# A change to a kernel

A Trainium2 kernel in raw Bass. Each change is traced through the code before it is run; then its result is given, and at the end why.

## The inputs

From the reference program:

~~~python
D_MODEL = 1024
BATCH = 1
SEQ = 256
DEPTH = 2
DEC_BATCH = 8
DEC_SEQ = 1
PAST_LEN = 256
PAGE_SIZE = 128
N_A_LAYERS = DEPTH // 2
N_B_LAYERS = DEPTH - N_A_LAYERS
N_DENSE = (DEPTH + 1) // 2
N_MOE = DEPTH // 2
GLA_HEADS = 4
GLA_KEY_DIM = D_MODEL // 2
GLA_VAL_DIM = D_MODEL
GLA_DK = GLA_KEY_DIM // GLA_HEADS
GLA_DV = GLA_VAL_DIM // GLA_HEADS
GLA_GATE_RANK = 16
GLA_GATE_NORM = 16.0
GLA_CHUNK = 64
GLA_IN_DIM = 2 * GLA_KEY_DIM + 2 * GLA_VAL_DIM + GLA_GATE_RANK
SB_HEADS = 16
SB_HEAD_DIM = D_MODEL // SB_HEADS
SB_QBLOCK = 128
SB_BIAS_INIT = -7.0
D_FF = 2816
N_EXPERTS = 8
TOP_K = 2
D_FF_EXPERT = 3584
EPS = 1e-6
kernel_name = "yoco_gla_stickbreaking_adaln_decoder_step"
~~~

The reference program's inputs, by name, type and shape:

~~~text
x_prompt: float32 [1, 256, 1024]
x_sample: float32 [8, 1, 1024]
cache_k: float32 [20, 128, 16, 64]
cache_v: float32 [20, 128, 16, 64]
state_gla: float32 [1, 8, 4, 128, 256]
page_table: int32 [8, 2]
c_prompt: float32 [1, 1024]
c_sample: float32 [8, 1024]
ada_w: float32 [2, 1024, 6144]
ada_b: float32 [2, 6144]
norm_mix: float32 [2, 1024]
norm_ffn: float32 [2, 1024]
gla_w_in: float32 [1, 1024, 3088]
gla_w_gate2: float32 [1, 16, 512]
gla_b_gate: float32 [1, 512]
gla_norm: float32 [1, 256]
gla_w_out: float32 [1, 1024, 1024]
kv_norm: float32 [1024]
kv_ada_w: float32 [1024, 2048]
kv_ada_b: float32 [2048]
kv_w: float32 [1024, 2048]
sb_w_q: float32 [1, 1024, 1024]
sb_b: float32 [1, 16]
sb_w_out: float32 [1, 1024, 1024]
ffn_w_gate_up: float32 [1, 1024, 5632]
ffn_w_down: float32 [1, 2816, 1024]
moe_w_router: float32 [1, 1024, 8]
moe_b_router: float32 [1, 8]
moe_w_gate_up: float32 [1, 8, 1024, 7168]
moe_w_down: float32 [1, 8, 3584, 1024]
final_norm: float32 [1024]
final_ada_w: float32 [1024, 2048]
final_ada_b: float32 [2048]
~~~

## The kernel

This version passes the check below. Parts that the changes do not touch are left out, as marked.

~~~python
from contextlib import ExitStack
import concourse.bass as bass
from concourse import mybir
ALU = mybir.AluOpType
ACT = mybir.ActivationFunctionType
AX = mybir.AxisListType
F32 = mybir.dt.float32
F32R = mybir.dt.float32r
U32 = mybir.dt.uint32
I32 = mybir.dt.int32
P = 128
D = 1024
KC = D // P
# ... lines 14 to 27 left out
FF, FE, NE = 2816, 3584, 8
# ... lines 29 to 39 left out
CAP = 96
ROUNDS = 3
OUT = D // (ROUNDS + 1)
ROUNDS_AT = (3, 3, 2, 3, 3, 3, 3, 2)
CAP_AT = [STRIP * r for r in ROUNDS_AT]
LIGHT = [p for p in range(len(ROUNDS_AT)) if ROUNDS_AT[p] == 2]
# ... lines 46 to 62 left out
FIRST_OF = [PART_OF.index(part) for part in PART_OF]
# ... lines 64 to 83 left out
    SLOT_AT.append(SLOT_AT[TILE_AT[STAYS[tile]]] if tile in STAYS else (SLOT_AT[-1] + 1) % RING if SLOT_AT else 0)
    BEFORE.append(max((n for n, s in enumerate(SLOT_AT[:-1]) if s == SLOT_AT[-1]), default=None))
BASE = SLOT_AT[-1] + 1
OLD_SLOTS = [(BASE + j) % RING for j in range(RING)]
LAST_IN = [max(n for n, s in enumerate(SLOT_AT) if s == slot) for slot in OLD_SLOTS]
HALVES = ((0, 512), (2048, 384))
HALF_TILES = 4
UP_TILES = 4 * HALF_TILES
DOWN_CHUNKS = (4, 4, 4, 4, 3, 3, 3, 3)
PER_E = UP_TILES + len(DOWN_CHUNKS)
EARLY_TILE = ("ada", 30)
# ... lines 95 to 101 stand in the diff
SPLIT = [t for t in STREAM if t[0] not in ("k_cache", "v_cache", "ada")]
UNIT_AT = {t: 4 * n for n, t in enumerate(SPLIT)}
LATE = [UNIT_AT[kind, 0] + m for kind in ("gla_in", "gla_out", "sb_out") for m in range(AHEAD)]
NU = 4 * len(SPLIT)
BLOCKS = ([("gla_in", i) for i in range(24)] + [("gla_out", i) for i in range(8)] + [("ffn_up", i) for i in range(44)]
          + [("ffn_down", i) for i in range(8)] + [("sb_q", i) for i in range(8)] + [("kv", i) for i in range(16)]
          + [("sb_out", i) for i in range(8)])
BLOCK_AT = {k: n for n, k in enumerate(BLOCKS)}
BY_ACT = ("gla_in", "kv", "sb_q")
NEVER = -1.0e30
ELSEWHERE = 1000.0
# ... lines 113 to 122 left out
def build(nc, A, O, cap=CAP):
    y_prompt, y_sample, k_prompt, v_prompt, gla_prompt, k_sample, v_sample, gla_sample = O
    ctx = ExitStack()
    with ctx:
# ... lines 127 to 156 left out
        before = sb("before", [P, P])
# ... lines 158 to 166 left out
        psum = ctx.enter_context(nc.psum_tensor("psum", [P, 8 * 512], F32))
        pb = [psum[:, i * 512:(i + 1) * 512] for i in range(8)]
        stages = ctx.enter_context(ExitStack())
        def st_sb(stage, name, shape, dt=F32):
            return stage.enter_context(nc.sbuf_tensor(name, shape, dt))
# ... lines 172 to 281 left out
        place = st_sb(over_h_tok, "place", [CAP, 2, TP])
        over_h_tok.close()
        h_tok = st_sb(stage, "h_tok", [P, TT, D])
        place_s = st_sb(stage, "place_s", [CAP, NE, NB])
        slot_m = st_sb(stage, "slot_m", [P, NE, TT])
        slot_no = st_sb(stage, "slot_no", [P, CAP])
        token_r = st_sb(stage, "token_r", [P, TT, 2], F32R)
        row_from = st_sb(stage, "row_from", [P, NE], U32)
        x_tok = st_sb(stage, "x_tok", [P, 2, D])
        e_ring += [st_sb(stage, "e_ring2", [P, TILE])] + [ring[slot] for slot in OLD_SLOTS]
        gathered = ExitStack()
        routing = ExitStack()
        picks = st_sb(routing, "picks", [P, NE * TT, CAP], F32R)
        routing.close()
        row_bc = st_sb(gathered, "row_bc", [P, 3, D])
        xe_rows = st_sb(gathered, "xe_rows", [CAP, D])
        xe = st_sb(gathered, "xe", [P, KC, CAP])
        at = st_sb(gathered, "at", [P, FEC, CAP])
        silu_e = st_sb(gathered, "silu_e", [P, ROUNDS * 512])
# ... lines 301 to 307 stand in the diff
        gathered.close()
# ... lines 309 to 315 stand in the diff
        gated = st_sb(stage, "gated", [P, 2, T])
        act_m = st_sb(stage, "act_m", [P, FEC, T])
        ytok = st_sb(stage, "ytok", [P, TT, D])
        stage.close()
        def sel(b):
            return ident[0:NB, b:b + 1].to_broadcast([NB, P])
        S = {}
        def named(*names):
            for n in names:
                S[n] = sem(n)
        named("consts", "c_zero", "small_loaded", "c_loaded", "x_loaded", "vec_turned", "vec_kept",
# ... lines 327 to 329 left out
              "hh_ready", "hsh_ready", "hsl_ready", "hl_ready", "kept_act", "kept_dve", "silu_done", "act_step", "dve_step",
              "r_done", "r_kept", "out_gates", "gate_done", "log_sig", "args_ready", "exps_ready", "decayed",
              "scores_done", "scores_kept",
              "v_turned", "v_kept", "o_done", "o_scaled", "o_root", "o_rstd", "u_done", "state_ready", "kvs_turned", "kvs_kept", "k_rows_ready",
              "q_pad_ready", "outer_done", "o_turned", "o_gated", "o_hi", "os_scaled", "os_turned",
              "s_updated", *(f"s0_moved{b}" for b in range(NB)),
              "os_done", "state_stored", "act_ready", "act_hi_ready", "kv_turned",
              "kv_kept", "kv_stored", "qs_turned", "qs_kept", "q_stored", *(f"q_row{i}_loaded" for i in range(Q_ROWS)),
              "att_consts", "bias_ready", "z_s_ready",
              "prod0_ready", "prod1_ready", "z_done", "soft_ready",
              "l_ready", "rc_done", "p_exp", "pv_done", "abs_s", "soft_s", "l_s", "rcs_done", "args_s",
# ... lines 341 to 347 stand in the diff
              "pair_done", "pair_silu", "pair_kept", "gated_ready", "down_done", "down_kept", "experts_done",
              "y_turned", "y_kept", "y_stored")
        for general, sparse in (("gateT_done", "once_turned"),
                             ("gateT_kept", "once_kept"),
                             ("gbc_done", "last_gains"),
                             ("gate_half_done", "y_g_kept"),
                             ("pair_done", "x_final"),
                             ("pair_silu", "root_final"),
                             ("pair_kept", "y_final"),
                             ("gated_ready", "back_turned"),
                             ("down_done", "ss_s"),
# ... lines 359 to 365 left out
        for early, late in (("c_loaded", "e_ring0_loaded"), ("x_loaded", "e_ring1_loaded"), ("vec_turned", "e_ring2_loaded")):
            S[late] = S[early]
# ... lines 368 to 388 left out
        def unit(v, kind, n, ks=4):
            k, c = {"ffn_down": (ks, P)}.get(kind, (KC, P))
# ... lines 391 to 412 left out
        def expert_cols(j, k, lo, n):
            width = 4 * HALVES[j // (2 * HALF_TILES)][1] if j < UP_TILES else D
            return e_ring[j % E_RING][:, k * width + lo:k * width + lo + n]
# ... lines 416 to 429 left out
        def _(eng):
# ... lines 431 to 433 left out
            def load(j, expert):
                i = j % PER_E
                if i < UP_TILES:
                    lo, width = HALVES[i // (2 * HALF_TILES)]
# ... lines 438 to 440 left out
                    src = up[expert, k * P:(k + n) * P, c:c + 4 * width]
                else:
                    n = DOWN_CHUNKS[i - UP_TILES]
                    lo = sum(DOWN_CHUNKS[:i - UP_TILES]) * P
                    width = OUT
                    src = down[expert, lo:lo + n * P, :]
                return (e_ring[j % E_RING][:, 0:n * 4 * width].rearrange("p (k c) -> p k c", k=n),
# ... lines 448 to 512 left out
        def _(eng):
# ... lines 514 to 595 left out
            for t, outs in ((0, (k_prompt, v_prompt)), (1, (k_prompt, v_prompt)), (2, (k_sample, v_sample))):
                for s, o in enumerate(outs):
# ... lines 598 to 626 left out
        def _(eng):
# ... lines 628 to 650 left out
            def ada_strips(i, half):
                whole = len(ADA_PARTS[PART_OF[i]]) > 1
                for g in range(STRIPS):
                    at = half * STRIPS + g
                    k = 2 * (i - FIRST_OF[i]) + half if whole else at
                    last = eng.matmul(part_bank(i)[g * STRIP:(g + 1) * STRIP, :], c_pad[:, k, :],
                                      cols8(slot("ada", i))[:, at, :], start=half == 0 and i == FIRST_OF[i],
                                      stop=half == 1 and i == LAST_OF[i], skip_group_check=True)
# ... lines 659 to 726 left out
            def project(kind, n_tiles, m, first=0, then=None):
                for i in range(first, n_tiles):
                    for js in ((0, 1, 2), (3,)) if i == 0 and m in (IN_FFN, IN_Q) else ((0,), (1,), (2,), (3,)):
# ... lines 730 to 732 left out
                        for k in range(KC):
                            if i == 0 and 0 in js:
                                if k == 0 and m in SHORT_IN:
                                    eng.wait_ge(S["hsl_ready"], SHORT_IN.index(m) + 1)
# ... lines 737 to 831 left out
            def outputs_s(b):
# ... lines 833 to 836 left out
                for g in range(GH):
                    last = eng.matmul(pb[4][g * STRIP:(g + 1) * STRIP, 0:DV], q_pad[:, g, b * STRIP:(b + 1) * STRIP],
                                      s0[b][:, g, :], start=b == 0, stop=b == NB - 1, skip_group_check=True)
# ... lines 840 to 848 left out
            project("gla_in", 6, IN_GLA, first=1, then=lambda i: i in AFTER_IN and AFTER_IN[i][0](*AFTER_IN[i][1:]))
# ... lines 850 to 881 left out
            for i in range(11):
# ... lines 883 to 885 left out
                project("ffn_up", i + 1, IN_FFN, first=i, then=behind_up)
# ... lines 887 to 925 left out
            def z_products(g):
# ... lines 927 to 930 left out
                for a in range(2):
                    eng.matmul(to[a][:, 0:384], sixty_fourth[:], bias_r[:, 2 * g + a:2 * g + a + 1].to_broadcast([P, 384]),
                               start=True, stop=False, skip_group_check=True)
                for a in range(2):
                    eng.matmul(to[a][:, 0:256].rearrange("p (s t) -> p s t", s=2), ident_r[:],
                               never[:].unsqueeze(1).to_broadcast([P, 2, P]), start=False, stop=False, skip_group_check=True)
                for n, (s, t) in enumerate(((0, 0), (1, 1), (0, 1))):
                    for a in range(2):
                        last = eng.matmul(to[a][:, n * P:(n + 1) * P], kvq[heads[a], g, s * P:(s + 1) * P],
                                          kvq[heads[a], 16 + g, t * P:(t + 1) * P], start=False, stop=True,
                                          skip_group_check=True)
                last.then_inc(S["z_done"], 1)
            def later_sums(g):
                eng.wait_ge(S["l_ready"], g + 1)
                lg = l_buf[:, g % 2, :, :]
                for a in range(2):
                    eng.matmul(pb[2 * (g % 2) + a][:, 0:384], neg_after[:], lg[:, a, :], start=False, stop=False,
                               skip_group_check=True)
                for a in range(2):
                    last = eng.matmul(pb[2 * (g % 2) + a][:, 256:384], neg_ones[:], lg[:, a, P:2 * P], start=False, stop=True,
                                      skip_group_check=True)
                last.then_inc(S["rc_done"], 1)
            def values(g):
# ... lines 954 to 958 left out
                for n, (s, t) in enumerate(((0, 0), (0, 1), (1, 1))):
                    for a in range(2):
                        last = eng.matmul(to[a][:, t * P:(t + 1) * P], kvtok[:, s, v[a]], pg[:, a, (0, 2, 1)[n] * P:((0, 2, 1)[n] + 1) * P],
                                          start=s == 0, stop=s == t, skip_group_check=True)
                last.then_inc(S["pv_done"], 1)
            def values_s(i):
# ... lines 965 to 969 left out
                for page in range(PAGES):
                    for g in range(STRIPS):
                        a, odd = g % 2, g // 2
                        lo = (odd * 2 + page) * D + a * 512
                        last = eng.matmul(pb[5][g * STRIP:(g + 1) * STRIP, :], zs[:, page, 2 * i + odd, :], vt[:, lo:lo + 512],
                                          start=page == 0, stop=page == PAGES - 1, skip_group_check=True)
                        if page == PAGES - 1:
                            last.then_inc(S["opv_done"], 1)
            def own_rows(i, done):
                eng.wait_ge(S["own_ready"], i + 1)
                eng.wait_ge(S["hl_ready"], IN_SB_OUT * KC + done)
                for j in range(4):
                    last = eng.matmul(rows_s.rearrange("p (a j) b -> p a j b", a=2)[:, :, j, 2 * i:2 * i + 2],
                                      own_v.rearrange("p h d -> p (h d)")[:, j * P:(j + 1) * P],
                                      sel_own.rearrange("p (a o) -> p a o", a=2), start=True, stop=True, skip_group_check=True)
# ... lines 985 to 993 left out
            for g in range(G + 1):
# ... lines 995 to 1007 left out
                if g == 1:
                    eng.wait_ge(S["l_s"], 1)
                    neg = pb[5][:, 0:P].rearrange("p (b h) -> p b h", b=NB), pb[5][:, P:2 * P].rearrange("p (b h) -> p b h", b=NB)
                    eng.matmul(neg[0], neg_after[:], ls[:, 0, :, :], start=True, stop=False, skip_group_check=True)
                    eng.matmul(neg[0], neg_ones[:], ls[:, 1, :, :], start=False, stop=True, skip_group_check=True)
                    eng.matmul(neg[1], neg_after[:], ls[:, 1, :, :], start=True, stop=True, skip_group_check=True).then_inc(S["rcs_done"], 1)
# ... lines 1014 to 1055 left out
            def find(e, bank):
                for t in range(TT):
                    last = eng.matmul(bank[0:CAP, 2 * e:2 * e + 2], picks[0:TOK[t], e * TT + t, :], token_r[0:TOK[t], t, :],
# ... lines 1059 to 1069 left out
            ada_turn(31)
            eng.wait_ge(S["most_ready"], 1)
            busiest = eng.value_load(most[0:1, 0:1], min_val=0, max_val=T)
            with eng.If(busiest <= cap):
                eng.wait_ge(S["last_gains"], 1)
                for n, row in enumerate((mod[:, GATE[FFN1]:GATE[FFN1] + KC, 0], gain[:, FINAL, :, 0],
                                         mod[:, SHIFT[FINAL]:SHIFT[FINAL] + KC, 0])):
                    last = eng.transpose(pb[2][0:KC, n * P:(n + 1) * P], row, ident[:])
                last.then_inc(S["once_turned"], 1)
                def turn_rows(bank0, n):
                    for a in range(2):
                        for k in range(4):
                            last = eng.transpose(pb[bank0 + a][:, k * CAP:k * CAP + n], xe_rows[0:n, (4 * a + k) * P:(4 * a + k + 1) * P],
                                                 ident[0:n, 0:n])
                        last.then_inc(S["xe_turned"], 1)
                def up_rounds(outs, tokens, j, k, width, first, stop):
                    pieces = expert_cols(j, k, 0, 4 * width).rearrange("p (c s i) -> p c s i", c=4, s=4)
                    for r in range(len(outs)):
                        for s in range(4):
                            last = eng.matmul(outs[r][s * STRIP:(s + 1) * STRIP, :].rearrange("p (c i) -> p c i", c=4),
                                              tokens[:, r * STRIP:(r + 1) * STRIP], pieces[:, :, s, :], start=first, stop=stop,
                                              skip_group_check=True)
                    return last
                def rounds(outs, tokens, j, k, width, first, stop, opens):
                    for r in range(ROUNDS):
                        start = first and r in opens
                        w, rest = expert_cols(j, k, r * width, width), expert_cols(j, k, ROUNDS * width, width)
                        for g in range(ROUNDS):
                            strip = slice(g * STRIP, (g + 1) * STRIP)
                            eng.matmul(outs[r][strip, :], tokens[:, strip], w, start=start, stop=stop, skip_group_check=True)
                        last = eng.matmul(outs[r][CAP:P, :], tokens[:, r * STRIP:(r + 1) * STRIP], rest, start=start, stop=stop,
                                          skip_group_check=True)
                    return last
                def light_rounds(outs, tokens, j, k, width, first, stop):
                    for r in range(2):
                        for s in range(4):
                            w = expert_cols(j, k, (2 * r + s // 2) * width, width)
                            last = eng.matmul(outs[r][s * STRIP:(s + 1) * STRIP, :], tokens[:, s % 2 * STRIP:(s % 2 + 1) * STRIP], w,
                                              start=first and r == 0, stop=stop, skip_group_check=True)
                    return last
                def down_outs(e):
                    return [psum[:, Y_BANKS[e] * 512 + r * OUT:Y_BANKS[e] * 512 + (r + 1) * OUT] for r in range(ROUNDS_AT[e])]
# ... lines 1112 to 1120 left out
                def find_weights():
                    eng.wait_ge(S["gates_kept"], 1)
                    for e in range(NE):
                        for t in range(TT):
                            n = TOK[t]
                            last = eng.matmul(pb[5][0:CAP, e:e + 1], picks[0:n, e * TT + t, :].bitcast(F32), gate_tok[0:n, t, e:e + 1],
                                              start=t == 0, stop=t == TT - 1)
                    last.then_inc(S["weights_found"], 1)
                def spread_row(n):
                    if n == 0:
                        eng.wait_ge(S["weights_kept"], 1)
                    else:
                        eng.wait_ge(S["row_kept"], n)
                    for k in range(KC):
# ... lines 1135 to 1156 stand in the diff
                    eng.wait_ge(S["y_e_kept"], NE + 1)
                    for k in range(KC):
                        last = eng.matmul(pb[3][:, k * NB:(k + 1) * NB], y_e[0:n, k * P:(k + 1) * P], place_s[0:n, NE - 1, :],
                                          start=True, stop=True)
# ... lines 1161 to 1167 stand in the diff
                                          y_g[0:n, c * 512:(c + 1) * 512], start=True, stop=True)
                    last.then_inc(S["back_turned"], 1)
                turn_x()
                eng.wait_ge(S["expert_rows"], 16)
                turn_rows(6, CAP_AT[0])
                eng.wait_ge(S["once_kept"], 5)
                for e in range(NE):
                    eng.wait_ge(S["xe_act_kept"], e + 1)
                    eng.wait_ge(S["xe_dve_kept"], e + 1)
# ... lines 1177 to 1182 stand in the diff
                                eng.wait_ge(S["gate_up_kept"], 2 * e + half)
                            if tile == 0 and s == 1 and e + half == 0:
                                eng.wait_ge(S["rows_placed"], 6)
                            expert_landed(eng, e, j)
                            width = HALVES[half][1]
                            outs = [pb[ROUNDS_AT[e] * s + r][:, 0:width] for r in range(ROUNDS_AT[e])]
                            for n in range(2):
                                k = 2 * tile + n
                                last = up_rounds(outs, xe[:, k, :], j, n, width, k == 0, k == KC - 1)
                        else:
                            i = j - UP_TILES
                            if i in (0, 4):
# ... lines 1195 to 1202 stand in the diff
                                if e in LIGHT:
                                    last = light_rounds(down_outs(e), at[:, c, :], j, k, OUT, c == 0, c == FEC - 1)
# ... lines 1205 to 1210 stand in the diff
                        if e == LIGHT[0] and j == WEIGHTS_AT:
# ... lines 1212 to 1221 stand in the diff
                eng.wait_ge(S["ss_s"], 1)
                eng.matmul(pb[4][:, 0:NB], ones[:], squares_s[:], start=True, stop=True).then_inc(S["sum_s"], 1)
                eng.wait_ge(S["hs_final"], 1)
                for k in range(KC):
                    last = eng.transpose(pb[5 + k // 4][0:NB, k % 4 * P:(k % 4 + 1) * P], h[:, k, TP:T], ident[:])
                last.then_inc(S["hs_turned"], 1)
            with eng.Else():
                eng.wait_ge(S["expert_rows"], 16)
                eng.wait_ge(S["down_kept"], 1)
                for t in range(TT):
                    n = TOK[t]
# ... lines 1233 to 1281 left out
        def _(eng):
# ... lines 1283 to 1287 left out
            def split(m, late=False):
# ... lines 1289 to 1296 left out
                if kind == "gla_out" and i == 0 and m % UNITS in S_UNITS:
                    eng.wait_ge(S[f"s0_moved{S0 + 2 * S_UNITS.index(m % UNITS)}"], 32)
# ... lines 1299 to 1315 left out
            def first_splits(kind, first=0):
                for m in range(first, AHEAD):
# ... lines 1318 to 1392 left out
            def split_during(kind, n_tiles, first=0):
                for u in range(4 * first, 4 * n_tiles):
# ... lines 1395 to 1571 left out
            with eng.If(busiest <= cap):
                def keep_rows(e, bank=3):
                    n = CAP_AT[e]
                    eng.wait_ge(S["xe_turned"], 2 * e + 1)
                    eng.copy(xe[:, 0:4, 0:n], pb[bank][:, 0:4 * CAP].rearrange("p (k c) -> p k c", k=4)[:, :, 0:n]).then_inc(S["xe_act_kept"], 1)
# ... lines 1577 to 1581 left out
                keep_rows(0, 6)
                def keep_row(n):
                    eng.wait_ge(S["row_spread"], n + 1)
                    eng.copy(row_bc[:, n, :].rearrange("p (b c) -> p b c", b=2), bank_pair(0)).then_inc(S["row_kept"], 1)
                def one_expert(e):
                    n = ROUNDS_AT[e]
                    for half in range(2):
                        width = HALVES[half][1]
                        if e == LIGHT[0] and half == 1:
                            for row in range(3):
                                keep_row(row)
                        eng.wait_ge(S["tile_used"], e * PER_E + (half * 2 + 1) * HALF_TILES)
                        if half == 1:
                            eng.wait_ge(S["gate_up_kept"], e * 2 + 1)
                        eng.activation(silu_e[:, 0:n * width].rearrange("p (r c) -> p r c", r=n),
                                       psum[:, 0:n * 512].rearrange("p (r c) -> p r c", r=n)[:, :, 0:width],
                                       ACT.Silu).then_inc(S["e_silu"], 1)
                def keep_last_columns(y):
                    for r in range(ROUNDS):
                        eng.copy(y[r * STRIP:(r + 1) * STRIP, ROUNDS * OUT:D], psum[CAP:P, 6 * 512 + r * OUT:6 * 512 + (r + 1) * OUT])
                def keep_first_columns(y):
                    eng.copy(y[0:CAP, 0:ROUNDS * OUT], psum[0:CAP, 6 * 512:6 * 512 + ROUNDS * OUT]).then_inc(S["y_e_kept"], 1)
                def keep_pieces(y, bank, odd):
                    n = 2 * STRIP
                    return eng.copy(y[0:n, :].rearrange("p (r s c) -> p r s c", r=2, s=2)[:, :, odd, :],
                                    pb[bank][odd * n:odd * n + n, :].rearrange("p (r c) -> p r c", r=2))
                eng.wait_ge(S["h_rows_sent"], 16 * TT)
                for e in range(NE - 1):
                    one_expert(e)
                    keep_rows(e + 1)
                    eng.wait_ge(S["tile_used"], e * PER_E + PER_E)
                    if e in LIGHT:
                        keep_pieces(y_of[e], Y_BANKS[e], 1)
                        keep_pieces(y_of[e], Y_BANKS[e], 0).then_inc(S["y_e_kept"], 1)
                    else:
                        keep_last_columns(y_of[e])
# ... lines 1618 to 1630 stand in the diff
                def put_out(t):
                    eng.wait_ge(S["y_final"], t + 1)
                    eng.dma_start(y_prompt[0, t * P:(t + 1) * P, :], x_tok[:, t, :]).then_inc(S["y_stored"], 16)
                root_of(0)
                root_of(1)
                put_out(0)
                eng.wait_ge(S["sum_s"], 1)
                eng.activation(squares_s[:], pb[4][:, 0:NB], ACT.Sqrt, bias=tiny[:], scale=1.0 / D).then_inc(S["root_s"], 1)
                put_out(1)
                eng.wait_ge(S["hs_turned"], 1)
                link(eng.copy(y_e[0:NB, :], psum[0:NB, 5 * 512:7 * 512]))
                eng.dma_start(y_sample.rearrange("b s d -> (b s) d"), y_e[0:NB, :]).then_inc(S["y_stored"], 16)
# ... lines 1643 to 1661 left out
        def _(eng):
# ... lines 1663 to 1667 left out
            def split(m, late=False):
# ... lines 1669 to 1673 left out
                if kind == "gla_out" and i == 0 and m % UNITS in S_UNITS:
                    eng.wait_ge(S[f"s0_moved{S0 + 2 * S_UNITS.index(m % UNITS) + 1}"], 32)
                eng.tensor_tensor(unit(w_lo, kind, m, ks), quarter(slot(kind, i), kind, m % 4, ks),
                                  unit(w_hi, kind, m, ks), ALU.subtract).then_inc(S["lo_ready"], 1)
            def first_splits(kind, first=0):
                for m in range(first, AHEAD):
# ... lines 1680 to 1754 left out
            eng.wait_ge(S["hsh_ready"], SHORT.index(MIX0) + 1)
# ... lines 1756 to 1765 left out
            def norm(m):
# ... lines 1767 to 1780 left out
                if m in SHORT:
                    for k in range(KC + 1):
                        if k < KC:
                            scale_short(m, k)
                        if k == 0:
                            eng.wait_ge(S["hsh_ready"], SHORT.index(m) + 1)
# ... lines 1787 to 1796 left out
            def split_during(kind, n_tiles, first=0):
                for u in range(4 * first, 4 * n_tiles):
# ... lines 1799 to 1963 left out
            for half in range(2):
                split_during("ffn_down", DOWN_ROWS * half + DOWN_ROWS - 1, first=DOWN_ROWS * half)
# ... lines 1966 to 1983 left out
            eng.wait_ge(S["hsh_ready"], SHORT.index(KV) + 1)
# ... lines 1985 to 2060 left out
            eng.tensor_scalar(slot_no[:], iota[:, 0:CAP], -ELSEWHERE, None, ALU.add)
# ... lines 2062 to 2064 left out
            for at_place, rank in ((0, -1), (1, 2), (LIGHT[0], 0), (LIGHT[1], 1)):
# ... lines 2066 to 2095 left out
            def pick_rows(lo, hi):
                n = (hi - lo) * TT
                return eng.tensor_tensor(picks[:, lo * TT:hi * TT, :], slot_no[:].unsqueeze(1).to_broadcast([P, n, CAP]),
                                         slot_m[:, lo:hi, :].rearrange("p e t -> p (e t)").unsqueeze(2).to_broadcast([P, n, CAP]),
# ... lines 2100 to 2107 left out
            link(eng.tensor_scalar(load_of[:, 1:NE], size_rank[:, 1:NE], float(len(LIGHT)), float(STRIP), ALU.is_lt, ALU.mult))
# ... lines 2109 to 2112 left out
            eng.tensor_copy(row_from[0:CAP, 0:1], pb[4][0:CAP, 0:1]).then_inc(S["rows_placed"], 1)
# ... lines 2114 to 2129 left out
            with eng.If(busiest <= cap):
# ... lines 2131 to 2136 left out
                found = pb[3][0:CAP, 2:2 * NE].rearrange("p (e n) -> p e n", n=2)[:, :, 0]
                by_place = by_pair[0:CAP, 1:NE, 1:NE]
                link(eng.tensor_tensor(by_place, is_at[0:CAP, 1:NE, 1:NE], found.unsqueeze(1).to_broadcast([CAP, NE - 1, NE - 1]),
                                       ALU.mult))
                link(eng.tensor_reduce(size_key[0:CAP, 1:NE], by_place, AX.X, ALU.add))
                eng.tensor_copy(row_from[0:CAP, 1:NE], size_key[0:CAP, 1:NE]).then_inc(S["rows_placed"], 2)
                eng.tensor_tensor(gate_tok[:], hit[:], per_expert(w1[:, 0:TT]), ALU.mult)
                link(eng.tensor_tensor(by_second[:], hit2[:], per_expert(w2[:, 0:TT]), ALU.mult))
                eng.tensor_tensor(gate_tok[:], gate_tok[:], by_second[:], ALU.add).then_inc(S["gates_kept"], 1)
                def keep_rows(e, bank=4):
                    n = CAP_AT[e]
                    eng.wait_ge(S["xe_turned"], 2 * e + 2)
                    eng.tensor_copy(xe[:, 4:KC, 0:n],
                                    pb[bank][:, 0:4 * CAP].rearrange("p (k c) -> p k c", k=4)[:, :, 0:n]).then_inc(S["xe_dve_kept"], 1)
                def gate_rows():
                    n = 2 * STRIP
                    pieces = lambda v, odd: v.rearrange("p (r s c) -> p r s c", r=2, s=2)[:, :, odd, :]
                    eng.tensor_tensor(pieces(y_g[0:n, :], 0), pb[Y_BANKS[-1]][0:n, :].rearrange("p (r c) -> p r c", r=2),
                                      pieces(row_bc[0:n, 0, :], 0), ALU.mult).then_inc(S["y_g_kept"], 1)
                    eng.wait_ge(S["y_e_kept"], NE)
                    eng.tensor_tensor(pieces(y_g[0:n, :], 1), pieces(y_e[0:n, :], 1), pieces(row_bc[0:n, 0, :], 1),
                                      ALU.mult).then_inc(S["y_g_kept"], 1)
                keep_rows(0, 7)
                eng.wait_ge(S["h_rows_sent"], 16 * TT)
                def keep_weights():
                    link(eng.tensor_copy(row_no[0:CAP, 0, :], row_from[0:CAP, :]))
                    for t in (1, 2):
                        eng.tensor_scalar(row_no[0:CAP, t, :], row_no[0:CAP, 0, :], float(-t * P), None, ALU.add)
                    eng.wait_ge(S["weights_found"], 1)
                    link(eng.tensor_tensor(by_pair[0:CAP, :, :], is_at[0:CAP, :, :],
                                           pb[5][0:CAP, 0:NE].unsqueeze(1).to_broadcast([CAP, NE, NE]), ALU.mult))
                    link(eng.tensor_reduce(weight_at[0:CAP, :], by_pair[0:CAP, :, :], AX.X, ALU.add))
                    eng.nop().then_inc(S["weights_kept"], 1)
                def place_expert(p):
                    n = CAP_AT[p]
                    if p >= 2:
                        eng.wait_ge(S["placed"], p - 1)
                    for t in range(TT):
                        to = place_s[0:n, p, :] if t == 2 else place[0:n, p % 2, t * P:(t + 1) * P]
# ... lines 2176 to 2184 stand in the diff
                def one_expert(e, in_front=((), ())):
                    rounds = ROUNDS_AT[e]
                    for half in range(2):
                        for also in in_front[half]:
                            also()
                        width = HALVES[half][1]
                        by_round = lambda v: v[:, 0:rounds * width].rearrange("p (r c) -> p r c", r=rounds)
                        eng.wait_ge(S["tile_used"], e * PER_E + (half + 1) * 2 * HALF_TILES)
                        eng.wait_ge(S["e_silu"], e * 2 + (half + 1))
                        if half == 1:
                            eng.wait_ge(S["at_kept"], e * 2 + 1)
                        eng.tensor_tensor(by_round(act_e), by_round(silu_e),
                                          psum[:, rounds * 512:2 * rounds * 512].rearrange("p (r c) -> p r c", r=rounds)[:, :, 0:width],
                                          ALU.mult).then_inc(S["gate_up_kept"], 1)
                        eng.wait_ge(S["gate_up_kept"], e * 2 + (half + 1))
                        lo, n = HALVES[half][0] // P, width // STRIP
                        for r in range(rounds):
# ... lines 2202 to 2234 stand in the diff
                    link(eng.reciprocal(square_sum[:, t:t + 1], square_sum[:, t:t + 1]))
                    eng.scalar_tensor_tensor(x_tok[:, t, :], scaled_x[:, t, :], square_sum[:, t:t + 1], row_bc[:, 2, :],
                                             ALU.mult, ALU.add).then_inc(S["y_final"], 1)
# ... lines 2238 to 2244 stand in the diff
                finish(0)
                scale(1)
                finish(1)
                eng.wait_ge(S["root_s"], 1)
                link(eng.reciprocal(squares_s[:], squares_s[:]))
                link(eng.tensor_tensor(hs, xs, squares_s[:].unsqueeze(1).to_broadcast([P, KC, NB]), ALU.mult))
                link(eng.tensor_tensor(hs, hs, gain[:, FINAL, :, 1:NC9], ALU.mult))
                eng.tensor_tensor(hs, hs, mod[:, SHIFT[FINAL]:SHIFT[FINAL] + KC, 1:NC9], ALU.add).then_inc(S["hs_final"], 1)
            with eng.Else():
                steps[0] = branched
                eng.tensor_tensor(gate_tok[:], hit[:], per_expert(w1[:, 0:TT]), ALU.mult)
# ... lines 2256 to 2264 left out
                with eng.Fori(0, NE) as it:
                    for n in range(FEC):
                        if n in (0, 16):
                            eng.wait_ge(S["pair_silu"], it * FEC + (16 if n == 0 else FEC))
                            eng.nop().then_inc(S["tile_used"], HALF_TILES)
# ... lines 2270 to 2276 left out
                        if n in (15, FEC - 1):
                            eng.nop().then_inc(S["tile_used"], HALF_TILES)
                    for n in range(64):
# ... lines 2280 to 2282 left out
                        if n % 8 == 7:
                            eng.nop().then_inc(S["tile_used"], 1)
                eng.wait_ge(S["down_kept"], NE * 64 + 1)
                eng.nop().then_inc(S["experts_done"], 1)
                norm(FINAL)
_OUTS = [(1, TP, D), (NB, 1, D), (1, TP, SH, SD), (1, TP, SH, SD), (1, 1, GH, DK, DV), (NB, 1, SH, SD), (NB, 1, SH, SD),
         (1, NB, GH, DK, DV)]
def kernel(**inputs):
# ... lines 2291 to 2300 left out
    outs = [nc.dram_tensor(f"out_{i}", s, F32, kind="ExternalOutput").ap() for i, s in enumerate(_OUTS)]
    build(nc, ins, outs)
    r = _run(nc, [arrays], core_ids=[0])
    return tuple(r.results[0][f"out_{i}"] for i in range(len(_OUTS)))
~~~

## The check

Each version is built for the chip and then run in the instruction-level simulator with its race detector on. The run must end, and the outputs must be finite and agree with the reference within bounds. A version can fail by a data race, a semaphore race, a deadlock, NaN or inf, wrong values, a read of memory that it has not written, or a refusal by the build. The simulator fills memory that was never written with NaN and refuses most reads of bytes that still belong to an earlier tile.

## Change 1, to the kernel above

~~~diff
--- before.py
+++ after.py
@@ -95,7 +95,8 @@
 ROWS_TURN_AT = 21
 WEIGHTS_AT = 4
 SPREAD_AT = (6, 8, 10)
-PLACE_AT = (4, 6, 8, 10, 12, 14, 16)
+PLACED_IN = {LIGHT[0]: range(LIGHT[0]), LIGHT[1]: range(LIGHT[0], len(ROUNDS_AT) - 1)}
+PLACE_AT = {0: 12, 1: 14, 2: 5, 3: 7, 4: 9, 5: 11, 6: 13}
 SAMPLES_AT = 18
 WORK = 13 * 1024 + 96
 WORK3 = WORK - 3 * P - SH
@@ -301,7 +302,7 @@
         act_e = st_sb(gathered, "act_e", [P, ROUNDS * 512])
         y_e = st_sb(gathered, "y_e", [P, D])
         y_g = st_sb(gathered, "y_g", [P, D])
-        y_more = st_sb(gathered, "y_more", [CAP, D])
+        y_more = st_sb(gathered, "y_more", [P, D])
         gate_s = st_sb(gathered, "gate_s", [NB, 2, NB])
         square_sum = st_sb(gathered, "square_sum", [P, 2])
         squares_s = st_sb(gathered, "squares_s", [P, NB])
@@ -309,7 +310,7 @@
         last_kept = y_g[0:KC, 0:3 * P]
         over_h = h[:].rearrange("p k t -> p (k t)")
         y_of = [over_h[:, 0:D], over_h[:, D:2 * D], scaled_x[:, 0, :], scaled_x[:, 1, :], y_g[:], y_e[:], y_more[:], y_e[:]]
-        Y_BANKS = [6] * (NE - 1) + [1]
+        Y_BANKS = [1 if p in LIGHT else 6 for p in range(NE)]
         TOKEN_BANKS = ((4, 5), (6, 7))
         gate_bc = st_sb(stage, "gate_bc", [P, NE, T])
         gateT = st_sb(stage, "gateT", [NE, T])
@@ -341,7 +342,7 @@
               "exps_s", "opv_done", "own_ready", "os_done_all", "os_hi", "os_lo", "logits_done",
               "order_ready", "gates_exp", "gates_exp_done", "gates_ready", "count_done", "most_ready", "h_tok_turned", "h_tok_kept",
               "lg_kept", "lg_turned", "rows_found", "rows_placed", "h_rows_sent", "expert_rows",
-              "gates_kept", "weights_found", "weights_kept", "row_spread", "row_kept", "place_ready", "placed",
+              "gates_kept", "weights_found", "weights_kept", "row_spread", "row_kept", "place_ready", "placed", "samples_added",
               "tile_used", "xe_turned", "xe_act_kept", "xe_dve_kept", "gate_up_kept", "e_silu",
               "y_e_kept",
               "down_part", "gateT_done", "gateT_kept", "gbc_done", "gbc_kept", "gate_half_done",
@@ -1135,22 +1136,23 @@
                         last = eng.matmul(pb[TOKEN_BANKS[0][k // 4]][:, k % 4 * P:(k % 4 + 1) * P], ident[0:KC, k:k + 1].to_broadcast([KC, P]),
                                           last_kept[:, n * P:(n + 1) * P], start=True, stop=True)
                     last.then_inc(S["row_spread"], 1)
-                def place_tokens(p):
+                def place_tokens(e, p):
                     n = CAP_AT[p]
-                    if p == 0:
-                        eng.wait_ge(S["y_e_kept"], NE - 1)
+                    if p == PLACED_IN[e][0]:
+                        eng.wait_ge(S["y_e_kept"], e)
                     eng.wait_ge(S["place_ready"], p + 1)
                     for t in range(2):
                         for c in range(2):
                             last = eng.matmul(pb[TOKEN_BANKS[t][c]], place[0:n, p % 2, t * P:(t + 1) * P],
-                                              y_of[p][0:n, c * 512:(c + 1) * 512], start=p == 0, stop=p == NE - 2)
+                                              y_of[p][0:n, c * 512:(c + 1) * 512], start=p == PLACED_IN[e][0], stop=p == PLACED_IN[e][-1])
                     last.then_inc(S["placed"], 1)
-                def place_samples():
-                    for p in range(NE - 1):
+                def place_samples(e):
+                    for p in PLACED_IN[e]:
                         n = CAP_AT[p]
                         for k in range(KC):
                             last = eng.matmul(pb[0][:, k * NB:(k + 1) * NB], y_of[p][0:n, k * P:(k + 1) * P], place_s[0:n, p, :],
-                                              start=p == 0 and k == 0, stop=p == NE - 2, skip_group_check=True)
+                                              start=p == PLACED_IN[e][0] and k == 0, stop=p == PLACED_IN[e][-1],
+                                              skip_group_check=True)
                     last.then_inc(S["back_turned"], 1)
                 def last_samples():
                     n = CAP_AT[-1]
@@ -1161,7 +1163,7 @@
                     last.then_inc(S["back_turned"], 1)
                 def last_tokens(t):
                     n = CAP_AT[-1]
-                    eng.wait_ge(S["x_final"], t + 1)
+                    eng.wait_ge(S["x_final"], 3 + t)
                     eng.wait_ge(S["y_g_kept"], 2)
                     for c in range(2):
                         last = eng.matmul(pb[TOKEN_BANKS[t][c]], place[0:n, (NE - 1) % 2, t * P:(t + 1) * P],
@@ -1177,6 +1179,8 @@
                     for j in range(PER_E):
                         if j < UP_TILES:
                             half, s, tile = j // (2 * HALF_TILES), j % (2 * HALF_TILES) // HALF_TILES, j % HALF_TILES
+                            if j == 0 and e == LIGHT[0] + 1:
+                                eng.wait_ge(S["samples_added"], 1)
                             if tile == 0 and s == 0 and e + half >= 1:
                                 eng.wait_ge(S["e_silu"], 2 * e + half)
                             if tile == 0 and s == 1 and e + half >= 1:
@@ -1195,8 +1199,8 @@
                                 eng.wait_ge(S["at_kept"], 2 * e + 1 + i // 4)
                             if i == 0 and e >= 1:
                                 eng.wait_ge(S["y_e_kept"], e)
-                            if i == 0 and e == NE - 1:
-                                eng.wait_ge(S["e_silu"], 2 * NE)
+                            if i == 0 and e in LIGHT:
+                                eng.wait_ge(S["e_silu"], 2 * e + 2)
                             expert_landed(eng, e, j)
                             for k in range(DOWN_CHUNKS[i]):
                                 c = sum(DOWN_CHUNKS[:i]) + k
@@ -1205,6 +1209,8 @@
                                 else:
                                     last = rounds(down_outs(e), at[:, c, :], j, k, OUT, c == 0, c == FEC - 1, opens=(0, 2))
                         last.then_inc(S["tile_used"], 1)
+                        if j == ROWS_TURN_AT and e == LIGHT[0]:
+                            eng.wait_ge(S["x_final"], 2)
                         if j == ROWS_TURN_AT and e + 1 < NE:
                             eng.wait_ge(S["expert_rows"], 16 * (e + 2))
                             turn_rows(3, CAP_AT[e + 1])
@@ -1212,10 +1218,11 @@
                             find_weights()
                         if e == LIGHT[0] and j in SPREAD_AT:
                             spread_row(SPREAD_AT.index(j))
-                        if e == NE - 1 and j in PLACE_AT:
-                            place_tokens(PLACE_AT.index(j))
-                        if e == NE - 1 and j == SAMPLES_AT:
-                            place_samples()
+                        for p in PLACED_IN.get(e, ()):
+                            if j == PLACE_AT[p]:
+                                place_tokens(e, p)
+                        if e in LIGHT and j == SAMPLES_AT:
+                            place_samples(e)
                 last_tokens(0)
                 last_tokens(1)
                 last_samples()
@@ -1618,13 +1625,13 @@
                         keep_first_columns(y_of[e])
                 one_expert(NE - 1)
                 eng.preload_act_table_set("sqrt_and_others")
-                eng.wait_ge(S["back_turned"], 1)
+                eng.wait_ge(S["back_turned"], 2)
                 eng.wait_ge(S["tile_used"], NE * PER_E)
                 keep_pieces(y_e, Y_BANKS[-1], 1).then_inc(S["y_e_kept"], 1)
                 eng.wait_ge(S["y_g_kept"], 1)
                 keep_pieces(y_e, Y_BANKS[-1], 0).then_inc(S["y_e_kept"], 1)
                 def root_of(t):
-                    eng.wait_ge(S["x_final"], 3 + t)
+                    eng.wait_ge(S["x_final"], 5 + t)
                     link(eng.activation(ring[0][:, t * D:(t + 1) * D], x_tok[:, t, :], ACT.Square, accum_out=square_sum[:, t:t + 1]))
                     eng.activation(square_sum[:, t:t + 1], square_sum[:, t:t + 1], ACT.Sqrt, bias=tiny[:],
                                    scale=1.0 / D).then_inc(S["root_final"], 1)
@@ -2176,9 +2183,9 @@
                         last = eng.tensor_scalar(to, iota[0:n, 0:TOK[t]], row_no[0:n, t, p:p + 1], weight_at[0:n, p:p + 1],
                                                  ALU.is_equal, ALU.mult)
                     last.then_inc(S["place_ready"], 1)
-                def early(t):
-                    sums = (act_e, silu_e)[t][:, 0:D]
-                    eng.wait_ge(S["placed"], NE - 1)
+                def early(e, t):
+                    sums = ((act_e, silu_e) if e == NE - 1 else (y_g, y_more))[t][:, 0:D]
+                    eng.wait_ge(S["placed"], PLACED_IN[e][-1] + 1)
                     link(eng.tensor_tensor(sums.rearrange("p (b c) -> p b c", b=2), bank_pair(t),
                                            row_bc[:, 0, :].rearrange("p (b c) -> p b c", b=2), ALU.mult))
                     eng.tensor_tensor(x_tok[:, t, :], x_tok[:, t, :], sums, ALU.add).then_inc(S["x_final"], 1)
@@ -2202,33 +2209,39 @@
                             turned = eng.transpose(at[:, lo:lo + n, r * STRIP:(r + 1) * STRIP].rearrange("p (c k) t -> p c k t", c=4),
                                                    act_e[:, r * width:(r + 1) * width].rearrange("p (c i k) -> p c k i", c=4, i=STRIP))
                         turned.then_inc(S["at_kept"], 1)
-                for e in range(NE - 1):
-                    one_expert(e, ((keep_weights,), ()) if e == LIGHT[0] else ((), ()))
-                    keep_rows(e + 1)
                 xs, hs = x[:, :, TP:T], h[:, :, TP:T]
                 def add_samples(bank):
                     got = pb[bank][:, 0:KC * NB].rearrange("p (k b) -> p k b", b=NB)
                     link(eng.tensor_tensor(tmp8[:], got, mod[:, GATE[FFN1]:GATE[FFN1] + KC, 1:NC9], ALU.mult))
                     link(eng.tensor_tensor(xs, xs, tmp8[:], ALU.add))
-                place_expert(0)
-                place_expert(1)
-                one_expert(NE - 1, ((lambda: place_expert(2), lambda: place_expert(3)),
-                                    (lambda: place_expert(4), lambda: place_expert(5), lambda: place_expert(6))))
+                def add_early(e):
+                    early(e, 0)
+                    early(e, 1)
+                    eng.wait_ge(S["back_turned"], 1 + LIGHT.index(e))
+                    add_samples(0)
+                    eng.nop().then_inc(S["samples_added"], 1)
+                for e in range(NE - 1):
+                    if e == LIGHT[0]:
+                        one_expert(e, ((keep_weights,), (lambda: place_expert(0), lambda: place_expert(1))))
+                        eng.wait_ge(S["row_kept"], 3)
+                        add_early(e)
+                    else:
+                        one_expert(e)
+                    keep_rows(e + 1)
+                place_expert(2)
+                place_expert(3)
+                one_expert(NE - 1, ((lambda: place_expert(4),), (lambda: place_expert(5), lambda: place_expert(6))))
                 eng.wait_ge(S["at_kept"], 2 * NE)
-                eng.wait_ge(S["row_kept"], 3)
                 place_expert(NE - 1)
-                early(0)
-                early(1)
-                eng.wait_ge(S["back_turned"], 1)
-                add_samples(0)
+                add_early(NE - 1)
                 eng.wait_ge(S["tile_used"], NE * PER_E)
                 gate_rows()
                 def add_last(t):
-                    eng.wait_ge(S["back_turned"], 2 + t)
+                    eng.wait_ge(S["back_turned"], 3 + t)
                     two = lambda v: v.rearrange("p (b c) -> p b c", b=2)
                     eng.tensor_tensor(two(x_tok[:, t, :]), bank_pair(t), two(x_tok[:, t, :]), ALU.add).then_inc(S["x_final"], 1)
                 def scale(t):
-                    eng.wait_ge(S["x_final"], 3 + t)
+                    eng.wait_ge(S["x_final"], 5 + t)
                     eng.tensor_tensor(scaled_x[:, t, :], x_tok[:, t, :], row_bc[:, 1, :], ALU.mult)
                 def finish(t):
                     eng.wait_ge(S["root_final"], t + 1)
@@ -2238,7 +2251,7 @@
                 add_last(0)
                 scale(0)
                 add_last(1)
-                eng.wait_ge(S["back_turned"], 4)
+                eng.wait_ge(S["back_turned"], 5)
                 add_samples(3)
                 link(eng.tensor_tensor(tmp8[:], xs, xs, ALU.mult))
                 eng.tensor_reduce(squares_s[:], tmp8[:].rearrange("p k b -> p b k"), AX.X, ALU.add).then_inc(S["ss_s"], 1)
~~~

### Trace

1. The diff, hunk by hunk.
 - Constants: `PLACED_IN`, and `PLACE_AT` becomes a dict.
 - `y_more` grows from `[CAP, D]` to `[P, D]`.
 - `Y_BANKS` becomes 1 for every light place and 6 otherwise.
 - New semaphore `samples_added`.
 - `place_tokens(e, p)` and `place_samples(e)` (PE): banks 4 to 7 and bank 0, with waits on `y_e_kept` and `place_ready`.
 - `last_tokens`: the `x_final` threshold becomes 3 + t.
 - PE expert loop: a `samples_added` wait at the start of expert 3, an `e_silu` wait before light down products, and an `x_final` wait at `ROWS_TURN_AT`; placing now happens in both light experts.
 - ACT: `back_turned` 2, and `x_final` 5 + t.
 - DVE: `early(e, t)`, `add_early`, reordered `place_expert` calls, shifted `x_final` and `back_turned` thresholds.

2. Constants by hand. `ROUNDS_AT = (3, 3, 2, 3, 3, 3, 3, 2)` gives `LIGHT = [2, 7]`. `PLACED_IN` is {2: 0..1, 7: 2..6}, so each of places 0 to 6 occurs once. `Y_BANKS` is 6, 6, 1, 6, 6, 6, 6, 1. `PER_E` = 16 + 8 = 24. Expert 2 places p=0 after j=12 and p=1 after j=14, and its samples after j=18. Expert 7 places at 5, 7, 9, 11, 13 and samples at 18.

3. Space and the new operands. `y_more` gains no bytes per partition, since only its partition count grows. `early(2, t)` writes `y_g` and `y_more` with 128 partitions, which the new shape permits. Those names are `y_of[4]` and `y_of[6]`, written by ACT in experts 4 and 6. `y_g` also carries `last_kept`, which PE reads in `spread_row`. DVE waits `row_kept` 3 before `add_early(2)`, and `row_kept` follows `row_spread`, so that reuse is ordered.

4. Could the new counts deadlock? `x_final` takes 2 increments in expert 2, 2 in expert 7 and 2 from `add_last`. `last_tokens(t)` at 3 + t, `scale` at 5 + t and `root_of` at 5 + t match. `back_turned`: 1 from expert 2, 1 from expert 7, then tokens 3 and 4, samples 5. ACT's wait for 2, `add_last`'s 3 + t and the final 5 match. At j=21 of expert 2 PE waits `x_final` 2. DVE needs `tile_used` 64 (after j=15), `placed` 2 (after j=14) and `row_kept` 3, all supplied earlier by PE or by ACT's half 1. No cycle shows.

5. Bank 0 in expert 2. ACT's second SiLU reads banks 0 and 1. PE at i=0 now waits `e_silu` 2·2+2 = 6, so both banks are free before the down product enters bank 1 and before `place_samples` enters bank 0. DVE reads bank 0 in `add_samples(0)` and then raises `samples_added` by a `nop`. Its last `link`ed add depends on the read, though the body of `link` is left out. PE waits for it at j=0 of expert 3. Bank 0 is guarded as far as these lines show.

6. Banks 4 and 5 in expert 2. `spread_row(2)` writes both after j=10 (`TOKEN_BANKS[0]` = (4, 5)). ACT's `keep_row(2)` copies `bank_pair(0)` and raises `row_kept` to 3. `early` shows that `bank_pair(0)` holds what `TOKEN_BANKS[0]` received, though its definition is left out. After j=12 `place_tokens(2, 0)` writes bank 4 with `start=True`. What orders that after ACT's copy?
 - `y_e_kept` >= 2 was reached at the end of expert 1 on ACT, before `keep_row`.
 - `place_ready` >= 1 comes from DVE's `place_expert(0)`, in front of half 1. Nothing there waits on `row_kept` or on the sixth `e_silu`.
 - `gate_up_kept` >= 5 at j=12 follows only SiLU of half 0, which on ACT precedes all three `keep_row` calls.
 Before the change the wait was `y_e_kept` >= 7, which lies behind every `keep_row` in ACT's order. Here no printed wait orders ACT's read of row 2 against the placing write.

7. Bank 1 after expert 2. Its down result stands in bank 1, `Y_BANKS[2]`. On ACT the order is `one_expert(2)`, `keep_rows(3)`, `eng.wait_ge(S["tile_used"], 72)`, then two `keep_pieces(y_of[2], 1, ...)`, the second raising `y_e_kept` to 3. On PE, j=23 of expert 2 raises `tile_used` to 72, and PE goes on to expert 3, j=0. There `outs = [pb[3 * 0 + r] ...]` for r = 0, 1, 2, so banks 0, 1 and 2 are written with `first` true.
 The waits PE meets before that:
 - `xe_act_kept` 4: raised in ACT's `keep_rows(3)`, before `keep_pieces`.
 - `xe_dve_kept` 4: a DVE event that does not wait on `y_e_kept`.
 - `samples_added` 1: DVE, after `placed` 2 and `back_turned` 1.
 - `e_silu` 6: already reached at j=16 of expert 2.
 - `expert_landed`: its body is left out; it concerns the weight tile.
 The wait `eng.wait_ge(S["y_e_kept"], e)` stands at `i == 0`, j=16 of expert 3, after all sixteen up tiles.

8. Does anything close step 7? With bank 6 the old arrangement was covered, because bank 6 is next written by a down product or a later user, after the `y_e_kept` wait. For bank 1 the next writer is the up product of the following expert. PE and ACT are both released by `tile_used` 72 at nearly the same moment: ACT reads bank 1, all 128 partitions over its two copies, while PE rewrites the same bank and quadrants. The Trainium skill's PSUM page says two engines on one bank and quadrant at once are not arbitrated and raise a collision, and it asks for a semaphore guard by bank. None is printed.

9. The last light place. Expert 7 has no following up product. `keep_pieces(y_e, 1, 1)` and `gate_rows` share bank 1 between ACT and DVE. ACT reads the quadrants 64 to 127 and DVE reads 0 to 63 first; ACT's second copy of 0 to 63 waits `y_g_kept` 1. That is ordered, and `last_samples` uses bank 3.

10. Weighing. The counts balance and no hang or size fault appears. Two unordered pairs remain: PE placing into banks 4 and 5 against ACT's `keep_row(2)` (step 6), and PE's expert 3 up product into bank 1 against ACT's `keep_pieces` for expert 2 (step 7). Step 6 comes first in time; step 7 is the more certain overlap, since both sides start from the same increment. Wrong values could follow from either, but the detector should report the unordered PSUM accesses first. The forecast is a data race.

Verdict before the run: it fails with a data race (chance of passing: 4 in 100).

### Result

The version failed with a data race.

~~~text
PsumBankConflict: PSUM bank conflict (core 0): PE WRITE(psum) and the earlier Activation READ(psum) both use PSUM bank 4, partitions 0-31, and nothing orders them: the earlier instruction is Activation instruction #467 and engine PE is only synchronized with Activation instructions through #466.
Prior Instruction I-14403 : ACT TensorCopy wait:S[row_spread]>=3 out=[dt.float32@row_bc_set+2048:[[3072, 128], [1, 1024]]] in=[dt.float32@psum_set+2048:[[4096, 128], [1, 1024]]]  update:S[row_kept]++1
Current Instruction I-8317 :  PE Matmult wait:S[place_ready]>=1 out=[dt.float32@psum_set+2048:[[4096, 128], [1, 512]]] in=[dt.float32@h_set:[[2112, 96], [1, 512]], dt.float32@place_set:[[512, 96], [1, 128]]] start_tensor_calc=True stop_tensor_calc=False tile_size=(128, 128) tile_position=(0, 0) 
~~~

## Trying a fix

Step 6 found it: Activation #467, waiting `row_spread` 3, is `keep_row(2)` reading bank 4; PE's `place_tokens(2, 0)`, behind `place_ready` 1, reaches only #466. PE must wait `row_kept` 3 before opening the sums. Step 7's same slip in bank 1 needs `y_e_kept` 3 before expert 3.

~~~diff
--- before.py
+++ after.py
@@ -1140,4 +1140,5 @@
                     n = CAP_AT[p]
                     if p == PLACED_IN[e][0]:
+                        eng.wait_ge(S["row_kept"], 3)
                         eng.wait_ge(S["y_e_kept"], e)
                     eng.wait_ge(S["place_ready"], p + 1)
@@ -1181,4 +1182,5 @@
                             half, s, tile = j // (2 * HALF_TILES), j % (2 * HALF_TILES) // HALF_TILES, j % HALF_TILES
                             if j == 0 and e == LIGHT[0] + 1:
+                                eng.wait_ge(S["y_e_kept"], e)
                                 eng.wait_ge(S["samples_added"], 1)
                             if tile == 0 and s == 0 and e + half >= 1:
~~~

The third `row_kept` comes after ACT's last row copy and needs only the spread after j=10, so the wait at j=12 cannot close a cycle. The third `y_e_kept` needs `tile_used` 72 and the rows turned at j=21, both before expert 3. No count or space changes. The remaining risk is a hidden overlap in the left-out lines, such as an earlier user of `y_g`, `y_more` or `x_tok`; the printed orders favour a pass. Chance of passing: 84 in 100.

The patched version passed the check.

The pass confirms both waits together: they close no cycle and the outputs agree. The patch cures the reported pair and the bank 1 pair. The second wait was not tested alone, so its need rests on the printed lines. It stands before all of expert 3's first up product, so it also holds back banks 0 and 2, which do not need it. The patched version was not run on a chip.

## Why change 1 failed

The deciding rule is in the message and on the Trainium skill's PSUM page: the accesses of two engines to one bank and quadrant must be ordered, here by a semaphore wait or a chain of waits. The change let the placing products start in expert 2 behind `y_e_kept` 2, which ACT raises before any `keep_row`. In the passing kernel the placing products ran in expert 7 behind `y_e_kept` 7, which follows every `keep_row` on ACT's queue. Bank 6 kept the light result clear of the next up product. A chip could give wrong results too: the page says that hardware does not arbitrate and that colliding reads return wrong data.

The trace in hindsight. The forecast was right. Step 6 decided it, and found the pair that the message reports.

Step 8 is false: "PE and ACT are both released by `tile_used` 72". PE raises that increment and no printed PE line waits on it; PE's last gates are `xe_act_kept` 4, `xe_dve_kept` 4, `samples_added` 1, `e_silu` 6 and `expert_landed`. Step 10 repeats it: "both sides start from the same increment"; only ACT's wait does.

The second pair, bank 1, is real in the printed lines but was not reported by the failing run. The patched version lacks it, because PE waits `y_e_kept` 3 before expert 3's first up product.

Steps 5, 6 and 7 lean on unseen `link`, `bank_pair` and `expert_landed`; the message settles `bank_pair(0)`, at psum+2048.

To carry over. When PE work is moved to an earlier expert, or a result to another bank, check for each PSUM bank that PE next writes that a wait, direct or through a chain of waits, covers the last ACT or DVE access to that bank in the quadrants written, since a threshold lowered with the move may no longer imply it.
